# A change to a kernel

A Trainium2 kernel in raw Bass. Each change is traced through the code before it is run; then its result is given, and at the end why.

## The inputs

From the reference program:

~~~python
D_MODEL = 1024
BATCH = 1
SEQ = 256
DEPTH = 1
N_HEADS = 8
HEAD_DIM = 64
ATTN_WIDTH = N_HEADS * HEAD_DIM
ROPE_THETA = 10000.0
MOBA_BLOCK = 256
MOBA_TOPK = 3
Q_CHUNK = 64
SSM_GROUP_SIZE = 16
SSM_GROUPS = 32
SSM_WIDTH = SSM_GROUPS * SSM_GROUP_SIZE
SSM_STATE = 64
DT_MIN = 0.001
DT_MAX = 0.1
IN_WIDTH = SSM_WIDTH + 3 * ATTN_WIDTH + 2 * D_MODEL
N_EXPERTS = 32
TOP_K = 4
D_FF = D_MODEL
SWIGLU_ALPHA = 1.702
SWIGLU_LIMIT = 7.0
MOE_BLOCK = 128
NORM_EPS = 1e-6
NEG_INF = -1e30
DEPTH_2 = 2
NEG_INF_2 = -1e30
TINY = 1e-30
D_FF_2 = 2816
Q_BLOCK = 128
MLA_HEADS = 8
MLA_NOPE = 64
MLA_ROPE = 32
MLA_V = 64
MLA_Q_LORA = 256
MLA_KV_LORA = 128
GLA_HEADS = 4
GLA_DK = 64
GLA_DV = 128
GLA_GATE_RANK = 16
GLA_GATE_TAU = 16.0
GLA_CHUNK = 64
NSA_HEADS = 16
NSA_KV_GROUPS = 4
NSA_HEAD_DIM = 64
NSA_CMP_LEN = 32
NSA_CMP_STRIDE = 16
NSA_CMP_HIDDEN = 128
NSA_SEL_LEN = 64
NSA_TOP_N = 16
NSA_WINDOW = 512
NSA_Q_BLOCK = 64
NSA_FORCE_SCORE = 1e4
HY_IN = sum(HY_SPLITS)
def setup_inputs(seed=0):
    out = dict(first_inputs(seed))
    for name, value in second_inputs(seed + 1).items():
        if name != "x":
            out[name + "_2"] = value
    return out
def setup_inputs(seed=0):
    import zlib
    import numpy as np
    out = dict(_drawn_inputs(seed))
    spreads = {}
    factors = {'ffn_post_g': 3.179,
     'ssm_lam_re': 200.0,
     'b_gate': 8.0,
     'b_up': 8.0,
     'b_down': 8.0,
     'ffn_norm_2': 3.745,
     'mix_norm_2': 3.271,
     'mla_q_norm_2': 8.0,
     'mla_kv_norm_2': 8.0,
     'gla_b_a_2': 3.35,
     'gla_out_norm_2': 7.688,
     'nsa_pos_k_2': 21.42,
     'final_norm_2': 22.846,
     'nsa_pos_v_2': 23.142,
     'ssm_c_re': 4.657}
    for name, (base, spread) in spreads.items():
        noise = np.random.default_rng([zlib.crc32(name.encode()), seed]).standard_normal(out[name].shape)
        drawn = base * np.exp(spread * noise) if base else spread * noise
        out[name] = jnp.asarray(drawn.astype(out[name].dtype))
    for name, factor in factors.items():
        out[name] = (out[name] * factor).astype(out[name].dtype)
    return out
~~~

## The kernel

This version passes the check below. Parts that the changes do not touch are left out, as marked.

~~~python
from contextlib import ExitStack
import numpy as np
import concourse.bass as bass
from concourse import mybir
F32 = mybir.dt.float32
F32R = mybir.dt.float32r
BF16 = mybir.dt.bfloat16
I32 = mybir.dt.int32
ALU = mybir.AluOpType
ACT = mybir.ActivationFunctionType
AX_X = mybir.AxisListType.X
P = 128
S = 256
TT = S // P
D = 1024
KT = D // P
# ... lines 17 to 21 left out
DFF = 1024
# ... lines 23 to 26 left out
STEP_WIDTH = 2 * STEP_GATE + STEP_TILES * D
MOE_SLOTS = 64
MOE_STEPS = 2
MOE_COLS = 512
MOE_PIECE = 4096
# ... lines 32 to 49 left out
HEADS, HD = 8, 64
# ... lines 51 to 90 left out
SIGNALS = """small_loaded step_dve step_act step_pool
 cond_loaded x_loaded cond_sig cond_ready ada_ready ada_rows ada_landed1 ada_landed2 qkv_landed qkv_half gcol_ready gcol_done wide_ready wide_read
# ... lines 93 to 100 left out
 moe_bias moe_head
# ... lines 102 to 116 left out
    def wait(self, at=None):
# ... lines 118 to 125 left out
class Batch:
    def __init__(self, q, k, v, out, low=None, first=True, last=True, gate=None, cmp=None):
        self.q, self.k, self.v, self.out, self.low, self.first, self.last, self.gate, self.cmp = q, k, v, out, low, first, last, gate, cmp
# ... lines 129 to 181 left out
    before = list(order)
# ... lines 183 to 262 left out
    r, bank = k["ada_r"][:, g, :], k["ps"][(4, 0, 1)[g]]
    bias, gain = (k["ring"][it.slot][:, at + i * 512:at + (i + 1) * 512] for i in range(2))
    dve.wait_ge(s["ada_ready"], 3 + KT * g)
    vs.mark(dve.tensor_tensor(r, bank, bias, ALU.add))
    vs.wait()
    plus, times = (((64, 128), None), (None, (0, 64)), ((0, 64), (64, 128)))[g]
    if plus:
        lo, hi = plus
        vs.mark(dve.scalar_tensor_tensor(out=r[lo:hi, :], in0=r[lo:hi, :], scalar=1.0, in1=gain[lo:hi, :], op0=ALU.add, op1=ALU.mult))
    if times:
        lo, hi = times
        vs.mark(dve.tensor_tensor(r[lo:hi, :], r[lo:hi, :], gain[lo:hi, :], ALU.mult))
    vs.wait()
    dve.drain().then_inc(s["ada_rows"], 1)
def ada_columns_tensor(k, pe):
    s = k["sig"]
    pe.wait_ge(s["ada_rows"], 1)
    for c in range(4):
        mm = pe.matmul(k["ps"][6][:, 4 * c:4 * c + 4], k["ada_r"][:, 0, c * P:(c + 1) * P], con(k, "ident")[:, 0:P:32], start=True, stop=True)
    mm.then_inc(s["gcol_ready"], 1)
def ada_columns_vector(k, dve):
    s = k["sig"]
    dve.wait_ge(s["gcol_ready"], 1)
    dve.tensor_copy(k["gcol"][:, :], k["ps"][6][:, 0:16]).then_inc(s["gcol_done"], 1)
def modulation(k, kt):
    at = 4 * (kt % 4) + kt // 4
# ... lines 289 to 295 stand in the diff
    pe.wait_ge(s["ada_rows"], g + 2)
    if i == 1:
        pe.wait_ge(s["wide_read"], 1)
    sel = con(k, "ident")[:, 32 * c:32 * c + 1].to_broadcast([P, P])
    pe.matmul(k["ps"][wide_bank(i)][:, :], sel, k["ada_r"][:, g + 1, :], start=True, stop=True).then_inc(s["wide_ready"], 1)
def ada_wide_scalar(k, act, i):
    s = k["sig"]
    g, c = WIDE_ROWS[i]
    at = (2 + 2 * g) * D + c * 512
    act.wait_ge(s["wide_ready"], i + 1)
    act.activation(k["rows"][:, at:at + 512], k["ps"][wide_bank(i)][:, :], ACT.Copy).then_inc(s["wide_read"], 1)
def angles_vector(k, dve):
    s = k["sig"]
    vs = k["vs"]
    vs.mark(dve.tensor_copy(k["posf"][:, :], k["posi"][:, :]))
    vs.wait()
    ang, turns, tmp = k["rope"][:, 0, :], k["rope"][:, 1, :], k["rope"][:, 2, :]
    for name, col, freq, w in ANGLES:
        lo, hi = ANGLE_AT[name]
        vs.mark(dve.tensor_scalar(ang[:, lo:hi], con(k, freq), k["posf"][:, col:col + 1], None, ALU.mult))
    vs.wait()
    reduce_angle(dve, vs, ang, turns)
    fold_quarter(dve, vs, ang, tmp, turns)
    dve.drain().then_inc(s["angles_ready"], 1)
def reduce_angle(dve, vs, ang, turns):
# ... lines 321 to 341 left out
def norm_stats_scalar(k, act, i):
    s = k["sig"]
    for t in range(TT):
        act.wait_ge(s["x_ready"], 2 * i + t + 1)
        act.activation(k["xn"][:, t, :], k["x"][:, t, :], ACT.Square, accum_out=k["ss"][:, t:t + 1]).then_inc(s["sumsq"], 1)
# ... lines 347 to 350 left out
def stream_squares_scalar(k, act, i):
    s = k["sig"]
    for t in range(TT):
        act.wait_ge(s["x_ready"], stream_at(i) + 3 + t)
        act.activation(k["xn"][:, t, :], k["x"][:, t, :], ACT.Square, accum_out=k["ss"][:, t:t + 1]).then_inc(s["sumsq"], 1)
    act.wait_ge(s["meansq"], i + 1)
    act.activation(k["ss"][:, 2:4], k["ss"][:, 2:4], ACT.Sqrt).then_inc(s["root"], 1)
def token_scale_vector(k, dve, i, squared=False):
    s, vs = k["sig"], k["vs"]
    dve.wait_ge(s["sumsq"], 2 * i + 2)
    dve.tensor_scalar(k["ss"][:, 2:4], k["ss"][:, 0:2], 1.0 / D, EPS, ALU.mult, ALU.add).then_inc(s["meansq"], 1)
# ... lines 362 to 418 left out
def norm_rows_vector(k, dve, i):
# ... lines 420 to 422 left out
    dve.tensor_scalar(k["ss"][:, 2:4], k["ss"][:, 0:2], 1.0 / D, EPS, ALU.mult, ALU.add).then_inc(s["meansq"], 1)
# ... lines 424 to 426 left out
    for t in range(TT):
        dve.tensor_scalar(k["xn"][:, t, :], k["x"][:, t, :], k["ss"][:, 4 + t:5 + t], None, ALU.mult).then_inc(s["xn_ready"], 1)
# ... lines 429 to 446 left out
def norm_turn_tensor(k, pe, i):
    s = k["sig"]
    pe.wait_ge(s["xn_ready"], 2 * i + 2)
    for b in range(4):
        for kk in range(2):
            for t in range(TT):
                kt = 2 * b + kk
                mm = pe.transpose(k["ps"][b][:, (kk * 2 + t) * P:(kk * 2 + t + 1) * P], k["xn"][:, t, kt * P:(kt + 1) * P], con(k, "ident"))
# ... lines 455 to 686 left out
def angles_of(k, q):
    if q == 1:
        scratch = k["rows"][:, 0:2 * D]
# ... lines 690 to 768 left out
def ssm_tensor(k, pe):
# ... lines 770 to 814 left out
    for j in range(SSM_TILES):
# ... lines 816 to 821 left out
        if 11 <= j < 13:
            ada_wide_tensor(k, pe, j - 11)
# ... lines 824 to 855 left out
def rows_turn_tensor(k, pe, jobs):
    s = k["sig"]
    pe.wait_ge(s["rows_dve"], 2)
    pe.wait_ge(s["wide_read"], 2)
# ... lines 860 to 909 left out
def out_bank(k, u, single):
    return k["ps"][6] if single else k["ps"][6 + u.pair % 2]
def attend_tensor(k, pe, batches, out_free=None, between=None, after=None, fill=None, single=False):
    s = k["sig"]
    fill = fill or {}
    mask, ident = k["mask_b"][:, 0, :], k["mask_b"][:, 1, :]
    def masks(u, banks):
        ends = [[banks[side][:, lo + keys - P:lo + keys] for side in range(2)] for lo, keys in ((0, P), (P, S))]
        if u.q(0, 0).shape[0] == HD:
            for end in ends:
                for half in range(2):
                    for side in range(2):
                        rows = slice(HD * side, HD * (side + 1))
                        mm = pe.matmul(end[side][:, HD * half:HD * (half + 1)], k["mask_h"][rows, half, :], ident[rows, rows], start=False, stop=True, skip_group_check=True)
# ... lines 924 to 942 left out
    def weigh(u):
        pe.wait_ge(s["pT_copied"], u.n + 1)
        if single and u.pair - u.first_pair >= 1:
            pe.wait_ge(s["o_copied"], u.pair)
        elif u.first and u.pair - u.first_pair >= 2:
# ... lines 948 to 950 left out
        elif u.first and out_free is not None:
            pe.wait_ge(*out_free)
        o = out_bank(k, u, single)
        end = u.last and u.cmp is None
        for side in range(2):
            pe.matmul(o[HD * side:HD * (side + 1), 0:S], u.v(side, 0), k["probT"][:, u.n % 2, side, 0:S], start=u.first, stop=False)
# ... lines 957 to 966 left out
    for n, u in enumerate(batches):
        if n + 2 < len(batches):
            if ("score", n + 2) in fill:
                fill["score", n + 2]()
            score(batches[n + 2])
        if ("turn", n) in fill:
            fill["turn", n]()
# ... lines 974 to 976 left out
        if after is not None and n in after:
            after[n]()
    if "weigh" in fill:
        fill["weigh"]()
    weigh(batches[-1])
def attend_vector(k, dve, batches, ending=None, fill=None, between=None):
# ... lines 983 to 1011 left out
    for n, u in enumerate(batches):
        normalise(u)
        if fill is not None and n in fill:
            fill[n]()
# ... lines 1016 to 1025 left out
def attend_scalar(k, act, batches, ending=None, single=False):
# ... lines 1027 to 1040 left out
    def out(u):
        act.wait_ge(s["o_ready"], u.pair + 1)
        act.activation(u.out, out_bank(k, u, single)[:, 0:S], ACT.Copy).then_inc(s["o_copied"], 1)
# ... lines 1044 to 1071 left out
def nsa_batches(k):
    out = []
    for h in range(0, NSA_H, 2):
        g, at = h // (NSA_H // NSA_G), 3 * h
        for br, (kT, v) in enumerate(((k["ksT"], k["nkv"]), (k["kwT"], k["nwv"]))):
            quad = 32 * (h // 2 % 4)
            out.append(Batch(
# ... lines 1079 to 1081 left out
                out=k["cat_hi"][:, h // 2, :], low=k["cat_lo"][:, h // 2, :], first=br == 0, last=br == 1,
# ... lines 1083 to 1118 left out
def rows_split_high(k, act, name, rows):
    act.activation(k[name + "_hi"][:, :, :], rows, ACT.Copy).then_inc(k["sig"]["in_w_hi"], 1)
def rows_split_low(k, dve, name, rows):
    s = k["sig"]
    dve.wait_ge(s["in_w_hi"], MERGE_AT[name])
    low_part(dve, k[name + "_lo"][:, :, :], rows, k[name + "_hi"][:, :, :]).then_inc(s["in_w_lo"], 1)
# ... lines 1125 to 1135 left out
def merge_part_tensor(k, pe, p):
    s = k["sig"]
    i, r = divmod(p, 3)
    rows = "m" if r < 2 else ("ys", "ya")[i % 2]
    if r == 0 and i >= 2:
        pe.wait_ge(s["merged"], 2 * i - 2)
    if p == 9:
        pe.wait_ge(s["heads_T_act"], 4)
        pe.wait_ge(s["heads_T_dve"], 4)
    if p == 2:
        pe.wait_ge(s["o_copied"], 4)
    merge_split_ready(k, pe, "hT" if r < 2 else rows)
    merge_split_ready(k, pe, p)
    hi, lo = merge_high(k, p), merge_low(k, p)
    for kk in range(4):
        kt = 4 * (r % 2) + kk if r < 2 else kk
        w = [part[:, kk * 512:(kk + 1) * 512] for part in (hi, lo)]
        for t in range(TT):
            if p < 2 and t == 0:
                if p == 1:
                    pe.matmul(k["ps"][merge_bank(0, 0, 0)][:, :], k["m_hi"][:, kt, 0:P], w[1], start=False, stop=kk == 3)
                continue
            h = [k[f"{rows}_{part}"][:, kt, t * P:(t + 1) * P] for part in ("hi", "lo")]
            mm = split_product(pe, k["ps"][merge_bank(i, r // 2, t)][:, :], h, w, kt == 0, kk == 3 and r > 0)
    mm.then_inc(s["merge_ready"], 1)
def first_gate_tensor(k, pe, p, rows, low):
    s = k["sig"]
    pe.wait_ge(s["in_w_hi"], MERGE_AT[p])
    if rows == "m_lo":
        pe.wait_ge(s["in_w_lo"], MERGE_AT["hT"])
# ... lines 1166 to 1172 stand in the diff
def first_gate_fill(k, pe):
    def lows():
        for p in range(2):
            first_gate_tensor(k, pe, p, "m_lo", False)
    return {
        ("turn", 0): lambda: first_gate_tensor(k, pe, 0, "m_hi", False),
        ("score", 3): lambda: first_gate_tensor(k, pe, 1, "m_hi", False),
        ("turn", 3): lows,
        "weigh": lambda: first_gate_tensor(k, pe, 0, "m_hi", True)}
def merge_turn_tensor(k, pe, c):
    s = k["sig"]
    pe.wait_ge(s["merged"], 4 * c + 4)
    for b in range(2):
        for kk in range(2):
            for t in range(TT):
                lo = (4 * c + 2 * b + kk) * P
                mm = pe.transpose(k["ps"][b][:, (2 * kk + t) * P:(2 * kk + t + 1) * P], k["xn"][:, t, lo:lo + P], con(k, "ident"))
        mm.then_inc(s["heads_T"], 1)
def merge_turned_scalar(k, act, c):
    s = k["sig"]
    for b in range(2):
        act.wait_ge(s["heads_T"], 4 + 2 * c + b + 1)
        for kk in range(2):
            ins = act.activation(cat_part(k, 0, 4 * c + 2 * b + kk), k["ps"][b][:, kk * S:(kk + 1) * S], ACT.Copy)
        ins.then_inc(s["heads_T_act"], 1)
# ... lines 1198 to 1212 left out
def merge_gated_vector(k, dve, i):
# ... lines 1214 to 1216 left out
    for t in range(TT):
        dve.wait_ge(s["merge_sig"], 2 * i + t + 1)
        m, branch = k["msig"][:, t, :], k["ps"][merge_bank(i, 1, t)][:, :]
        row = k["xn"][:, t, c * 512:(c + 1) * 512]
# ... lines 1221 to 1375 left out
def post_norm_vector(k, dve, src, done, base, row):
    s, vs = k["sig"], k["vs"]
    def gained(u):
        half, t = divmod(u, 2)
        dve.wait_ge(done, u + 1)
        g = k["rows"][:, row * D + half * 512:row * D + (half + 1) * 512]
        vs.mark(dve.tensor_tensor(k["xn"][:, t, half * 512:(half + 1) * 512], src(half, t), g, ALU.mult))
    for u in range(3):
        gained(u)
    dve.wait_ge(done, 4)
    vs.mark(dve.tensor_tensor(k["ss"][:, 0:2], k["ss4"][:, :, 0], k["ss4"][:, :, 1], ALU.add))
    vs.wait()
    dve.tensor_scalar(k["ss"][:, 2:4], k["ss"][:, 0:2], 1.0 / D, EPS, ALU.mult, ALU.add).then_inc(s["post_mean"], 1)
    gained(3)
    dve.wait_ge(s["post_root"], base + 1)
    vs.mark(dve.reciprocal(k["ss"][:, 4:6], k["ss"][:, 2:4]))
    vs.wait()
    for t in range(TT):
        dve.scalar_tensor_tensor(out=k["x"][:, t, :], in0=k["xn"][:, t, :], scalar=k["ss"][:, 4 + t:5 + t], in1=k["x"][:, t, :], op0=ALU.mult, op1=ALU.add).then_inc(s["x_ready"], 1)
def moe_norm_scalar(k, act):
    s = k["sig"]
    for u in range(4):
        t, half = divmod(u, 2)
        act.wait_ge(s["moe_done"], u + 1)
        act.activation(k["junk"][:, :], k["total"][:, t, half * 512:(half + 1) * 512], ACT.Square, accum_out=k["ss4"][:, t, half:half + 1]).then_inc(s["post_square"], 1)
        act.wait_ge(s["post_square"], 4 + u + 1)
    act.wait_ge(s["post_mean"], 2)
    act.activation(k["ss"][:, 2:4], k["ss"][:, 2:4], ACT.Sqrt).then_inc(s["post_root"], 1)
def moe_norm_vector(k, dve):
    s, vs = k["sig"], k["vs"]
    def cols(half):
        return slice(half * 512, (half + 1) * 512)
    def gained(t, half):
        dve.wait_ge(s["moe_done"], 2 * t + half + 1)
# ... lines 1410 to 1415 stand in the diff
    vs.mark(dve.tensor_tensor(k["ss"][:, 0:2], k["ss4"][:, :, 0], k["ss4"][:, :, 1], ALU.add))
    vs.wait()
    dve.tensor_scalar(k["ss"][:, 2:4], k["ss"][:, 0:2], 1.0 / D, EPS, ALU.mult, ALU.add).then_inc(s["post_mean"], 1)
    gained(0, 1)
    dve.wait_ge(s["post_root"], 2)
    vs.mark(dve.reciprocal(k["ss"][:, 4:6], k["ss"][:, 2:4]))
    vs.wait()
    added(0, 0)
    added(1, 0)
    gained(1, 1)
    vs.wait()
    added(0, 1)
    added(1, 1)
class Unit:
    def __init__(self, n, p, at, width):
        self.n, self.p, self.at, self.width, self.light = n, p, at, width, width == 32
        self.first = self.last = None
class Event:
    def __init__(self, v, unit, i):
        self.v, self.unit, self.i = v, unit, i
        self.gate_parts = ((0, 2), (1, 3)) if unit.light else ((2 * i,), (2 * i + 1,))
        self.down_parts = (4, 5) if unit.light else (4 + i,)
        self.turn_at = self.down_at = v + 1
        self.begins, self.ends = i == 0, unit.light or i == 1
MOE_SECOND = 2
# ... lines 1441 to 1461 left out
def moe_plan():
    units, events, plan = [], [], []
    for a in range(MOE_SWEEPS):
        new, done = len(units), len(events)
        for p, kind in enumerate(MOE_KINDS):
# ... lines 1467 to 1471 left out
            for u, i in order:
                e = Event(len(events), u, i)
                u.first, u.last = e.v if e.begins else u.first, e.v
# ... lines 1475 to 1486 left out
def moe_stream():
# ... lines 1488 to 1497 left out
    first = [piece for piece in out if piece[:2] == (0, 0)]
    return first + [piece for piece in out if piece not in first], last
# ... lines 1500 to 1548 left out
def router_stats_scalar(k, act):
    s = k["sig"]
    for t in range(TT):
        act.wait_ge(s["x_ready"], 2 + t + 1)
        act.activation(k["xn"][:, t, :], k["x"][:, t, :], ACT.Square, accum_out=k["ss"][:, t:t + 1]).then_inc(s["sumsq"], 1)
# ... lines 1554 to 1560 left out
def router_stats_vector(k, dve):
# ... lines 1562 to 1572 left out
    dve.tensor_scalar(k["ss"][:, 2:4], k["ss"][:, 0:2], 1.0 / D, EPS, ALU.mult, ALU.add).then_inc(s["meansq"], 1)
# ... lines 1574 to 1579 left out
    u = MOE_PLAN[0].units[0]
    for t in range(TT):
        ins = dve.tensor_scalar(k["ones"][:, t, 0:MOE_SLOTS], con(k, "time", u.at, u.at + MOE_SLOTS), k["place"][:, t, FIRST_EXPERT:FIRST_EXPERT + 1],
                                k["ss"][:, 4 + t:5 + t], ALU.is_equal, ALU.mult)
    ins.then_inc(k["sig"]["moe_ones"], 1)
def router_tensor(k, pe):
    s = k["sig"]
    for t in range(TT):
        pe.wait_ge(s["x_ready"], 2 + t + 1)
        if t == 1:
            pe.wait_ge(s["gcol_done"], 4)
        for b in range(2):
            for kk in range(4):
                kt = 4 * b + kk
                mm = pe.transpose(k["ps"][2 * t + b][:, kk * P:(kk + 1) * P], k["x"][:, t, kt * P:(kt + 1) * P], con(k, "ident"))
            mm.then_inc(s["xT_ready"], 1)
    pe.wait_ge(s["gcol_done"], 3)
    for t in range(TT):
        pe.wait_ge(s["hT_act"], 2 + t + 1)
        pe.wait_ge(s["hT_dve"], 2 + t + 1)
        for kt in range(KT):
            c = kt % 4
            mm = pe.matmul(k["ps"][4 + t][32 * c:32 * c + 32, 0:P], k["wr"][:, kt * E:(kt + 1) * E], k["hT"][:, kt, t * P:(t + 1) * P], start=kt < 4, stop=kt >= 4)
        mm.then_inc(s["router_pe"], 1)
    for t in range(TT):
# ... lines 1605 to 1610 stand in the diff
        pe.matmul(bank[:, 2 * E:3 * E], k["one_row"][:, :], k["chosen"][:, t, :], start=t == 0, stop=t == TT - 1)
    for t in range(TT):
        for j in range(3):
            mm = pe.matmul(k["ps"][7][j * E:(j + 1) * E, 0:1], k["chosen"][:, t, :], k["one_row"][:, 0:1], start=t == 0, stop=t == TT - 1)
    mm.then_inc(s["router_pe"], 1)
    bank = k["ps"][5]
    pe.matmul(bank[:, 0:E], con(k, "before"), k["chosen"][:, 0, :], start=True, stop=True)
    pe.matmul(bank[:, E:2 * E], con(k, "before"), k["chosen"][:, 1, :], start=True, stop=False)
    pe.matmul(bank[:, E:2 * E], k["one_row"][:, :], k["chosen"][:, 0, :], start=False, stop=True).then_inc(s["router_pe"], 1)
    pe.wait_ge(s["router_dve"], ROUTER_DVE["keys_ready"])
    pe.matmul(k["ps"][7][0:1, E:2 * E], con(k, "expert")[0:E, :], k["perm"][0:E, :], start=True, stop=True)
# ... lines 1622 to 1627 stand in the diff
            mm = pe.transpose(k["ps"][3][0:E, (2 * kind + t) * P:(2 * kind + t + 1) * P], rows[:, t, :], con(k, "ident"))
    mm.then_inc(s["router_pe"], 1)
def sort_sums_tensor(k, pe):
    s = k["sig"]
    pe.wait_ge(s["router_dve"], ROUTER_DVE["weights_T_done"])
    for kind in range(2):
        for t in range(TT):
            mm = pe.matmul(k["ps"][2][:, (2 * kind + t) * E:(2 * kind + t + 1) * E], k["wT"][0:E, kind, t * P:(t + 1) * P], k["perm"][0:E, :], start=True, stop=True)
    mm.then_inc(s["router_pe"], 1)
def bias_tensor(k, pe):
    s = k["sig"]
    pe.wait_ge(s["bias_loaded"], 64)
    for t in range(TT):
        for half in range(2):
            mm = pe.matmul(k["ps"][6 - 2 * t + half][:, :], k["wT"][0:E, 1, t * P:(t + 1) * P], k["b_down"][0:E, half * 512:(half + 1) * 512], start=True, stop=True)
        mm.then_inc(s["y_init"], 1)
def router_vector(k, dve):
    s, vs = k["sig"], k["vs"]
    dve.wait_ge(s["router_pe"], ROUTER_PE["router_ready"])
    lg = k["logits"]
    dve.wait_ge(s["gcol_done"], 4)
    vs.wait()
    for t in range(TT):
        vs.mark(dve.scalar_tensor_tensor(out=lg[:, t, :], in0=k["ps"][6][:, t * E:(t + 1) * E], scalar=k["ss"][:, 4 + t:5 + t], in1=k["router_c"][:, :], op0=ALU.mult, op1=ALU.add))
    vs.wait()
# ... lines 1653 to 1683 left out
        vs.mark(dve.scalar_tensor_tensor(out=k["place"][:, t, :], in0=k["ps"][5][:, t * E:(t + 1) * E], scalar=1.0, in1=k["chosen"][:, t, :], op0=ALU.add, op1=ALU.mult))
# ... lines 1685 to 1687 left out
    vs.mark(dve.tensor_scalar(k["place"][:, :, :], k["place"][:, :, :], 1.0, None, ALU.subtract))
# ... lines 1689 to 1711 left out
def bias_split_vector(k, dve):
# ... lines 1713 to 1715 left out
    b, r, parts = k["b_gu"], k["b_rest"], k["b_parts"]
# ... lines 1717 to 1725 left out
    dve.tensor_copy(parts[hi, :], r[hi, :]).then_inc(s["moe_bias"], 1)
# ... lines 1727 to 1812 left out
def moe_tensor(k, pe, sweep, part="whole"):
    s = k["sig"]
    plan = MOE_PLAN[sweep]
    def gate_up(e, between):
# ... lines 1817 to 1836 left out
        if v == 0:
            pe.wait_ge(s["moe_bias"], 1)
# ... lines 1839 to 1848 left out
    def down(e):
# ... lines 1850 to 1857 left out
        for f in range(4):
# ... lines 1859 to 1864 left out
            for c, piece in enumerate(w):
                lo = j * P + (32 * (2 * c + h) if u.light else MOE_SLOTS * h)
                hid = k["moe_hT"][v % 4][:, lo:lo + u.width]
                for half in range(2):
                    at = f * D + half * 512
# ... lines 1870 to 2018 left out
def moe_scalar(k, act, sweep, part="whole", ends=False):
# ... lines 2020 to 2022 left out
    def gathered(g):
        q = max(g - 1, 0)
        lo, hi = gather_columns(g)
        if q >= 2:
            act.wait_ge(s["moe_gu"], units[2 * (q - 1)].first)
# ... lines 2028 to 2077 left out
def moe_ahead(k, sp, n):
    a, p, j = MOE_STREAM[n]
    sp.dma_start(k["pieces"][n][:, :], k["src"]["moe"][MOE_PIECES * FIRST_EXPERT + j, :, :]).then_inc(k["moe_landed"][n], 16)
# ... lines 2081 to 2120 left out
def ffn_tensor(k, pe, q, nxt=None):
# ... lines 2122 to 2167 left out
    def down(m):
# ... lines 2169 to 2174 left out
        def product(ff, t, half):
            acts = [ffn_acts(k, part, m)[:, ff, t * P:(t + 1) * P] for part in ("act_hi", "act_lo")]
            at = ff * D + half * 512
# ... lines 2178 to 2324 left out
def final_vector(k, dve):
    s, vs = k["sig"], k["vs"]
    dve.wait_ge(s["late_loaded"], 48)
    def gained(u):
# ... lines 2329 to 2331 left out
        vs.mark(dve.tensor_tensor(k["xn"][:, t, cols], k["x"][:, t, cols], k["final_row"][:, cols], ALU.mult))
    def mean(t):
# ... lines 2334 to 2336 left out
        dve.tensor_scalar(k["ss"][:, 2 + t:3 + t], k["ss"][:, t:t + 1], 1.0 / D, EPS, ALU.mult, ALU.add).then_inc(s["meansq"], 1)
    def finish(t):
# ... lines 2339 to 2341 left out
        dve.tensor_scalar(k["xn"][:, t, :], k["xn"][:, t, :], k["ss"][:, 4 + t:5 + t], None, ALU.mult).then_inc(s["xn_ready"], 1)
# ... lines 2343 to 2460 left out
def mla_turn_jobs(k):
    jobs, reads = [], []
    for b in range(4):
        for rows, dst in ((k["mq"], k["mqT"][0:MLA_QK, 2 * b:2 * b + 2, :].rearrange("p a b -> p (a b)")), (k["mk"], k["mkT"][b][0:MLA_QK, :])):
            jobs.append([(rows[:, t, h * MLA_QK:(h + 1) * MLA_QK], MLA_QK, ((h - 2 * b) * 2 + t) * P) for h in (2 * b, 2 * b + 1) for t in range(TT)])
            reads.append((dst, MLA_QK, 2 * S, *([MLA_QK ** -0.5] if rows is k["mq"] else [])))
# ... lines 2467 to 2672 left out
def nsa_query_rows(k, eng, steps, t, done, tmp):
    cos, sin = angle(k, k["cos"], f"b{t}"), angle(k, k["sin"], f"b{t}")
    rope_rotate(eng, steps, k["xn"][:, t, :].rearrange("p (h x) -> p h x", h=NSA_H), k["nq"][:, t, :].rearrange("p (h x) -> p h x", h=NSA_H),
                NSA_H, HD // 2, cos, sin, tmp)
    eng.drain().then_inc(done, 1)
def nsa_key_rows(k, eng, steps, t, w, done, tmp):
    cos, sin = angle(k, k["cos"], f"b{t}"), angle(k, k["sin"], f"b{t}")
    kd = k["kd"][:, t, w, :, :, :]
    rows = (k["nkv"], k["nwv"])[w]
    rope_rotate(eng, steps, kd[:, :, 0, :], rows[:, t, 0:NSA_G * HD].rearrange("p (h x) -> p h x", h=NSA_G), NSA_G, HD // 2, cos, sin, tmp)
# ... lines 2683 to 2689 left out
def nsa_turn_jobs(k):
# ... lines 2691 to 2696 left out
    four(lambda c, t: k["xn"][:, t, c * P:(c + 1) * P], k["nqT"], 8, HD ** -0.5)
# ... lines 2698 to 2850 left out
def program(nc, src, out):
    ctx = ExitStack()
    with ctx:
# ... lines 2854 to 2863 left out
        def place(stack, name, shape, dt=F32):
            t = stack.enter_context(nc.sbuf_tensor(name, shape, dt))
            k[name] = t
            return t
        a = ExitStack()
        front = [place(a, f"piece{i}", [P, MOE_PIECE]) for i in (3, 5, 6, 7, 4)]
        place(a, "b_parts", [P, 4 * DFF // 2], BF16)
# ... lines 2871 to 2881 left out
        behind = place(ctx, "behind_ring", [P, 5 * MOE_PIECE + DFF - 3 * SLOT])
        place(ctx, "x", [P, TT, D])
# ... lines 2884 to 2892 left out
        place(ctx, "xn", [P, TT, D])
# ... lines 2894 to 2937 left out
        place(one, "rows", [P, 6 * D])
        k["qk"] = k["rows"][:, 0:2 * D].rearrange("p (t d) -> p t d", t=TT)
# ... lines 2940 to 2957 left out
        place(a, "table", [P, 4, 2, SSM_Q, S])
        place(a, "ssm_r", [P, 2, 2, 2, S])
        a.close()
        tables = [k["table"][:, q, :, :, :].rearrange("p a b c -> p (a b c)") for q in range(4)]
        k["tmp_dve_mix"], k["tmp_pool"] = (tables[q].rearrange("p (a b) -> p a b", a=4) for q in range(2))
        k["ssm_sig"] = tables[2][:, 0:1024].rearrange("p (a b) -> p a b", a=2)
        a = ExitStack()
        merge_rooms.append(place(a, "merge_room2", [P, 2048], F32R)[:, :])
        place(a, "ya_lo", [P, 4, S], F32R)
        merge_rooms.append(place(a, "merge_room3", [P, 2048], F32R)[:, :])
        place(a, "ys_hi", [P, 4, S], F32R)
        a.close()
        k["merge_rooms"] = merge_rooms
        a = ExitStack()
        place(a, "qkT", [P, 8, S])
        place(a, "yaT", [P, 4, S])
        place(a, "prob", [P, 2, 2, 3 * P])
        place(a, "probT", [P, 2, 2, 3 * P])
        place(a, "msig", [P, 2, 512])
        place(a, "cat0", [P, 2, 4, S], F32R)
        place(a, "ya_hi", [P, 4, S], F32R)
        k["qT"], k["kT"] = k["qkT"][:, 0:4, :], k["qkT"][:, 4:8, :]
        a.close()
        mix.close()
        first = dict(k)
# ... lines 2983 to 2990 stand in the diff
        k["b_down"] = k["xeT"][:, 1, :, :].rearrange("p a b -> p (a b)")
        for name in ("logits", "wexp", "chosen", "place", "over", "level"):
            place(moe, name, [P, TT, E])
        place(moe, "wr", [P, KT * E])
        k["moe_hT"] = [work[:, 1280:1536], work[:, 1536:1792], k["moe_hT_2"][:, :], k["wr"][:, :]]
        place(moe, "cum", [P, TT * E])
        place(moe, "router_c", [P, E])
        place(moe, "top8", [P, TT, 8])
        for name in ("keys", "perm", "most"):
            place(moe, name, [P, E])
        place(moe, "perm_b", [P, E], BF16)
        place(moe, "counts", [P, 4])
        place(moe, "order", [P, E], I32)
        place(moe, "crowded", [P, 1], I32)
        k["moe_gate"], k["moe_sg"], k["moe_up"] = work[:, 0:256], work[:, 256:512], work[:, 512:768]
        k["junk_row"] = work[:, 0:1024]
        k["moe_h"] = work[:, 768:1280].rearrange("p (a b) -> p a b", a=2)
        k["y_sb"], k["shareT"] = work[:, 1792:2304], work[:, 2304:2560]
        k["lgT"] = work[:, 512:768]
        k["wT"] = k["y_sb"].rearrange("p (a b) -> p a b", a=2)
        k["pieces"] = over_mix + [front[0], front[4]] + front[1:4] + [over_rows]
        k["total"] = k["hT"][:, :, :].rearrange("p a b -> p (a b)").rearrange("p (t d) -> p t d", t=TT)
        moe.close()
        one.close()
        k["ring"] = first["ring"] = ring
        first.update({n: k[n] for n in ("b_down", "b_gu", "b_rest", "b_parts", "logits", "wexp", "wT", "chosen", "place", "over", "level", "cum", "top8", "keys", "wr", "router_c", "lgT",
# ... lines 3017 to 3057 left out
        second["rsig"], second["rsig2"] = k["xn"][:, :, 0:512], k["xn"][:, :, 512:1024]
# ... lines 3059 to 3077 left out
        f = first
# ... lines 3079 to 3085 left out
        moba, mla, nsa = moba_batches(f), mla_batches(second), nsa_batches(third)
        qk_jobs = [[(k["xn"][:, t, (2 * b + c) * P:(2 * b + c + 1) * P], P, (2 * c + t) * P) for c in range(2) for t in range(TT)] for b in range(4)]
        qk_reads = [(f["qkT"][:, 2 * b:2 * b + 2, :].rearrange("p a b -> p (a b)"), P, 2 * S, *([HD ** -0.5] if b < 2 else [])) for b in range(4)]
        qkv_dst = [f["qk"][:, :, 0:512], f["qk"][:, :, 512:1024], f["v"]]
        mix_bank = lambda half, t: k["ps"][4 + 2 * half + t][:, :]
        @block.sync
        def _(sp):
            def stream(items):
                for it in items:
                    if it.free is not None:
                        sp.wait_ge(*it.free)
                    name, i = it.src
                    if isinstance(it, Part):
                        sp.dma_start(k["ring"][it.slot][:, it.at:it.at + it.width], src[name][i, :, it.lo:it.lo + it.width]).then_inc(it.sem, 16)
                        continue
                    sp.dma_start(k["ring"][it.slot][:, 0:it.width], src[name][i, :, 0:it.width]).then_inc(k["landed"][it.slot], 16)
            s = k["sig"]
            sp.dma_start(f["cond"][:, 2 * KT:3 * KT], src["c"]).then_inc(s["cond_loaded"], 16)
            sp.dma_start(k["posi"][:, :], src["pos"]).then_inc(s["small_loaded"], 16)
            sp.dma_start(k["consts"][:, :], src["consts"]).then_inc(s["small_loaded"], 16)
            sp.dma_start(k["params"][:, :], src["params"]).then_inc(s["small_loaded"], 16)
            sp.dma_start(k["x"][:, :, :], src["x"].rearrange("o (t p) d -> p (o t) d", p=P)).then_inc(s["x_loaded"], 16)
            stream(before)
            sp.wait_ge(s["merge_ready"], 12)
            for j in range(3):
# ... lines 3111 to 3123 stand in the diff
            sp.wait_ge(s["out_ready"], 12)
            sp.dma_start(k["final_row"][:, :], src["final_norm"]).then_inc(s["late_loaded"], 16)
            for t in range(TT):
                sp.wait_ge(k["sig"]["xn_ready"], 2 * 8 + t + 1)
                sp.dma_start(out.rearrange("o (t p) d -> p (o t) d", p=P)[:, t, :], k["xn"][:, t, :]).then_inc(k["sig"]["stored"], 16)
            sp.wait_ge(k["sig"]["stored"], 16 * TT)
        @block.scalar
        def _(act):
            s = k["sig"]
            for each in (k, f, second, third):
                each["acs"] = Steps(act, s["step_act"]) if each is k else k["acs"]
            cond_scalar(f, act)
            act.wait_ge(s["small_loaded"], 48)
            ssm_prep_scalar(f, act, 0)
            act.wait_ge(s["x_loaded"], 16)
            act.drain().then_inc(s["x_ready"], 2)
            norm_stats_scalar(k, act, 0)
            ssm_prep_scalar(f, act, 1)
            ssm_turns_scalar(f, act, 0)
            angles_scalar(f, act)
            ssm_turns_scalar(f, act, 1)
            ssm_trig_scalar(f, act, 0)
            ssm_trig_scalar(f, act, 1)
            ssm_turns_scalar(f, act, 2)
            ssm_turns_scalar(f, act, 3)
            first_norm_scalar(f, act)
            ssm_trig_scalar(f, act, 2)
            act.wait_ge(s["proj_ready"], 1)
            act.activation(f["uT"][:, 0:2, :].rearrange("p a b -> p (a b)"), k["ps"][0][:, :], ACT.Copy).then_inc(s["proj_act"], 1)
            ssm_trig_scalar(f, act, 3)
            act.wait_ge(s["proj_ready"], 2)
            act.activation(f["uT"][:, 2:4, :].rearrange("p a b -> p (a b)"), k["ps"][1][:, :], ACT.Copy).then_inc(s["proj_dve"], 1)
            rows_read_scalar(f, act, qkv_dst, 0)
            gelu_scalar(f, act, 0)
            rows_read_scalar(f, act, qkv_dst, 1)
            gelu_scalar(f, act, 1)
            for i in range(2):
                ada_wide_scalar(f, act, i)
            rows_read_scalar(f, act, qkv_dst, 2)
            gelu_scalar(f, act, 2)
            gelu_scalar(f, act, 3)
            act.activation(f["m_hi"][:, :, :], k["hT"][:, :, :], ACT.Copy).then_inc(s["in_w_hi"], 1)
            glu_scalar(f, act)
# ... lines 3167 to 3180 stand in the diff
            ffn_weights_high(k, act, 0, 0, 0)
            ffn_scalar(k, act, 0, gain["ffn", 0], lambda: in_weights_high(second, act, HY_IN, 0, 0))
            for half in range(2):
                ffn_norm_scalar(second, act, 3, gain["mix", 0], half)
            in_weights_high(second, act, HY_IN, 0, 1)
            in_weights_high(second, act, HY_IN, 1, 0)
            stream_squares_scalar(k, act, 3)
            in_weights_high(second, act, HY_IN, 1, 1)
            hy_read(second, act, 0, 0)
            for t in range(TT):
                lora_squares_scalar(second, act, t)
            lora_root_scalar(second, act)
            hy_read(second, act, 0, 1)
            turned_copy(second, act, True, lora_rows(second, 0)[1], 4, HY_T + 2)
            turned_copy(second, act, True, lora_rows(second, 2)[1], 6, HY_T + 4)
            in_weights_high(second, act, HY_IN, 2, 0)
            gla_soft_scalar(second, act)
            in_weights_high(second, act, HY_IN, 2, 1)
            lora_read(second, act, 0, 0)
            gla_exp_scalar(second, act)
            hy_read(second, act, 0, 2)
            in_weights_high(second, act, HY_IN, 3, 0)
            lora_read(second, act, 0, 1)
            in_weights_high(second, act, HY_IN, 3, 1)
            turned_copy(second, act, True, gla_heads(second, 1)[1], 5, HY_T + 6)
# ... lines 3206 to 3247 left out
        def _(dve):
# ... lines 3249 to 3259 left out
            ssm_mix_vector(f, dve)
            ada_vector(f, dve, 0)
            ada_columns_vector(f, dve)
            first_norm_vector(f, dve)
            ssm_mix_ends_vector(f, dve)
            dve.drain().then_inc(s["ssm_prep_dve"], 1)
            ssm_angles(f, dve, 2)
            k["vs"].mark(dve.tensor_copy(k["mask_b"][:, 0, :], con(k, "causal")))
            k["vs"].mark(dve.tensor_copy(k["mask_b"][:, 1, :], con(k, "ident")))
            k["vs"].mark(dve.tensor_copy(k["mask_h"][:, :, :].rearrange("p a b -> p (a b)"), con(k, "causal_keys")))
            ssm_angles(f, dve, 3)
            ssm_first_vector(f, dve)
            ssm_vector(f, dve, range(0, 11))
            ada_vector(f, dve, 1)
            ssm_vector(f, dve, range(11, 16))
            ada_vector(f, dve, 2)
            ssm_skip(f, dve, 3)
            for t in range(TT):
                dve.wait_ge(*((s["proj_act"], 3) if t == 0 else (s["proj_dve"], 3)))
                rope_rotate(dve, k["vs"], k["xn"][:, t, :].rearrange("p (h x) -> p h x", h=16), f["qk"][:, t, :].rearrange("p (h x) -> p h x", h=16), 16, 32,
                            angle(k, k["cos"], f"a{t}"), angle(k, k["sin"], f"a{t}"), f["tmp_dve_mix"])
                dve.drain().then_inc(s["rows_dve"], 1)
            ssm_gate_vector(f, dve, 0)
            turn_read(f, dve, qk_reads, 0, 1)
            ssm_gate_vector(f, dve, 1)
# ... lines 3285 to 3290 stand in the diff
            sort_vector(f, dve)
            sweeps_vector(f, dve)
            moe_norm_vector(f, dve)
            ffn_weights_low(k, dve, 0, 0, 0)
            ffn_vector(k, dve, 0, gain["ffn", 0])
            in_weights_low(second, dve, HY_IN, 0, 0)
            for u in range(3):
                ffn_add_vector(k, dve, 0, u)
            ffn_norm_vector(second, dve, 3, gain["mix", 0], 0)
            ffn_add_vector(k, dve, 0, 3)
            ffn_norm_vector(second, dve, 3, gain["mix", 0], 1)
            in_weights_low(second, dve, HY_IN, 0, 1)
            in_weights_low(second, dve, HY_IN, 1, 0)
            token_scale_vector(k, dve, 3)
            in_weights_low(second, dve, HY_IN, 1, 1)
            hy_read(second, dve, 1, 0)
            lora_norm_vector(second, dve)
            turned_copy(second, dve, False, rank_rows(second)[1], 7, HY_T + 1)
            turned_copy(second, dve, False, lora_rows(second, 1)[1], 5, HY_T + 3)
            gla_gate_vector(second, dve)
            in_weights_low(second, dve, HY_IN, 2, 0)
            hy_read(second, dve, 1, 1)
            in_weights_low(second, dve, HY_IN, 2, 1)
            for t in range(TT):
                lora_read(second, dve, 1, t)
# ... lines 3316 to 3332 left out
            attend_vector(second, dve, mla, lambda: gla_turned_vector(second, dve), fill={0: lambda: gla_out_vector(second, dve)},
# ... lines 3334 to 3373 left out
            nsa_key_rows(third, dve, k["vs"], 1, 1, s["rows_dve"], k["tmp_dve"])
            nsa_turn_read(third, dve, 9, 1)
            attend_vector(third, dve, nsa)
            out_weights_low(third, dve, NSA_OUT, 1)
            for u in range(2):
                out_add_vector(third, dve, 8, u)
            ffn_weights_low(k, dve, 3, 0, 0)
            out_add_vector(third, dve, 8, 2)
            ffn_weights_low(k, dve, 3, 0, 1)
            ffn_norm_vector(k, dve, 7, gain["ffn", 3], 0)
            out_add_vector(third, dve, 8, 3)
            ffn_vector(k, dve, 3, gain["ffn", 3])
            final_vector(k, dve)
        @block.tensor
        def _(pe):
            s = k["sig"]
            for name, ahead in (("down_done", 2),):
                pe.drain().then_inc(s[name], ahead)
            norm_turn_tensor(k, pe, 0)
            pe.wait_ge(s["cond_ready"], 1)
            for j in range(3):
                ada_tensor(f, pe, j)
            ada_columns_tensor(f, pe)
            pe.wait_ge(s["hT_act"], 2)
            pe.wait_ge(s["hT_dve"], 2)
# ... lines 3399 to 3408 stand in the diff
            gather_tensor(f, pe, 0)
            sort_tensor(f, pe)
            sweeps(f, pe, moe_tensor)
            stream_turn_tensor(k, pe, 2, 0)
            ffn_tensor(k, pe, 0, nxt=3)
            in_first_tensor(second, pe, HY_IN)
            for t in range(TT):
                hy_project_tensor(second, pe, 0, t, (1,))
            hy_project_tensor(second, pe, 1, 0, (0,))
            pe.wait_ge(s["proj_act"], HY_BASE // 2 + 1)
            pe.wait_ge(s["proj_dve"], HY_BASE // 2 + 1)
            turn_one(second, pe, rank_rows(second)[0], 7)
            hy_project_tensor(second, pe, 1, 0, (1,))
            pe.wait_ge(s["lora_n"], 4)
            for c in range(3):
                turn_one(second, pe, lora_rows(second, c)[0], 4 + c)
            gla_gate_tensor(second, pe)
            hy_project_tensor(second, pe, 1, 1)
            lora_tensor(second, pe, 0)
            hy_project_tensor(second, pe, 2, 0)
            lora_tensor(second, pe, 1)
            hy_project_tensor(second, pe, 2, 1)
            pe.wait_ge(s["proj_act"], HY_BASE // 2 + 2)
            pe.wait_ge(s["proj_dve"], HY_BASE // 2 + 2)
            pe.wait_ge(s["lora_act"], 4)
# ... lines 3434 to 3461 left out
            attend_tensor(second, pe, mla, (s["gla_out"], 2), last_heads, fill={("score", 2): last_turned},
                          after={2: lambda: gla_turn_tensor(second, pe), 3: first_products})
# ... lines 3464 to 3510 left out
            attend_tensor(third, pe, nsa, (s["cmp_kT_read"], 2), window_keys, after={
# ... lines 3512 to 3532 left out
def on_rows(a, rows=P):
# ... lines 3534 to 3536 left out
def expert_pieces(gate, up, down_):
# ... lines 3538 to 3540 left out
    rows = down_.reshape(n, MOE_STEPS, 4, P, D).transpose(0, 1, 3, 2, 4).reshape(n, MOE_STEPS, P, MOE_PIECE)
    return np.concatenate([gate_up, rows], axis=1).reshape(n * MOE_PIECES, P, MOE_PIECE)
def ffn_pieces(gate, up, down_):
# ... lines 3544 to 3546 left out
    return np.concatenate([gate_up, down_.reshape(n, STEP_TILES, P, D).transpose(0, 2, 1, 3).reshape(n, P, -1)], axis=2)
# ... lines 3548 to 3579 left out
def layout(a):
# ... lines 3581 to 3613 left out
    arr["final_norm"] = np.broadcast_to(a["final_norm_2"], (P, D))
    rows = lambda v: np.repeat(v.reshape(4, 512), 32, axis=0)
    none = np.ones(D, np.float32)
    gains = np.stack([none, w["mix_pre_g"], w["mix_post_g"], none, w["ffn_pre_g"], w["ffn_post_g"]]).reshape(3, ADA_GROUP)
    arr["ada"] = np.zeros((9, P, SLOT), np.float32)
    for g in range(3):
# ... lines 3620 to 3623 left out
        arr["ada"][3 * g + 2, :, 2 * ADA_GROUP:ADA_TAIL] = np.concatenate([rows(a["ada_b"][0][cols]), rows(gains[g])], axis=1)
# ... lines 3625 to 3632 left out
    arr["b_gu"] = np.stack([w["b_gate"].reshape(E, 4, 256), w["b_up"].reshape(E, 4, 256)], axis=2).reshape(E, -1)
# ... lines 3634 to 3647 left out
    kcv = np.stack([part[1].reshape(D, NSA_G, HD), part[2].reshape(D, NSA_G, HD)], axis=2).reshape(D, 512)
# ... lines 3649 to 3654 left out
def kernel(**inputs):
# ... lines 3656 to 3660 left out
    out = nc.dram_tensor("out", (1, S, D), F32, kind="ExternalOutput").ap()
# ... lines 3662 to 3664 left out
~~~

## The check

Each version is built for the chip and then run in the instruction-level simulator with its race detector on. The run must end, and the outputs must be finite and agree with the reference within bounds. A version can fail by a data race, a semaphore race, a deadlock, NaN or inf, wrong values, a read of memory that it has not written, or a refusal by the build. The simulator fills memory that was never written with NaN and refuses most reads of bytes that still belong to an earlier tile.

## Change 1, to the kernel above

~~~diff
--- before.py
+++ after.py
@@ -289,7 +289,7 @@
     return k["gcol"][:, at + 2:at + 3], k["gcol"][:, at:at + 1]
 WIDE_ROWS = ((0, 0), (0, 1), (1, 2), (1, 3))
 def wide_bank(i):
-    return (0, 0, 6, 7)[i]
+    return (0, 0, 0, 1)[i]
 def ada_wide_tensor(k, pe, i):
     s = k["sig"]
     g, c = WIDE_ROWS[i]
@@ -1166,7 +1166,7 @@
     if low:
         pe.wait_ge(s["in_w_lo"], MERGE_AT[p])
     if p == 0 and rows == "m_hi" and not low:
-        pe.wait_ge(s["wide_read"], 4)
+        pe.wait_ge(s["wide_read"], 2)
     w = merge_low(k, p) if low else merge_high(k, p)
     for kk in range(4):
         pe.matmul(k["ps"][merge_bank(0, 0, 0)][:, :], k[rows][:, 4 * p + kk, 0:P], w[:, kk * 512:(kk + 1) * 512], start=p == 0 and rows == "m_hi" and not low and kk == 0, stop=False)
@@ -1410,6 +1410,7 @@
         vs.mark(dve.tensor_tensor(k["xn"][:, t, cols(half)], k["total"][:, t, cols(half)], k["rows"][:, 5 * D + half * 512:5 * D + (half + 1) * 512], ALU.mult))
     def added(t, half):
         dve.scalar_tensor_tensor(out=k["x"][:, t, cols(half)], in0=k["xn"][:, t, cols(half)], scalar=k["ss"][:, 4 + t:5 + t], in1=k["x"][:, t, cols(half)], op0=ALU.mult, op1=ALU.add).then_inc(s["x_ready"], 1)
+    dve.wait_ge(s["wide_read"], 4)
     gained(0, 0)
     gained(1, 0)
     dve.wait_ge(s["post_square"], 8)
@@ -1605,6 +1606,8 @@
         pe.wait_ge(s["router_dve"], ROUTER_DVE[f"folded_read {t}"])
         mm = pe.matmul(k["ps"][6][:, t * E:(t + 1) * E], k["lgT"][:, t * P:(t + 1) * P], con(k, "fold"), start=True, stop=True)
     mm.then_inc(s["router_pe"], 1)
+    for i in (2, 3):
+        ada_wide_tensor(k, pe, i)
     pe.wait_ge(s["router_dve"], ROUTER_DVE["chosen"])
     bank = k["ps"][6]
     for t in range(TT):
@@ -1622,6 +1625,7 @@
     pe.matmul(k["ps"][7][0:1, 2 * E:3 * E], k["counts"][0:E, 0:1], k["perm"][0:E, :], start=True, stop=True).then_inc(s["router_pe"], 1)
 def sort_tensor(k, pe):
     s = k["sig"]
+    pe.wait_ge(s["wide_read"], 4)
     pe.wait_ge(s["router_dve"], ROUTER_DVE["weights_ready"])
     for kind, rows in enumerate((k["place"], k["wtok"])):
         for t in range(TT):
@@ -2983,8 +2987,8 @@
         moe = ExitStack()
         over_mix = [place(moe, "piece0", [P, MOE_PIECE])]
         a = ExitStack()
-        place(a, "b_gu", [P, 2 * DFF])
-        place(a, "b_rest", [P, 2 * DFF])
+        k["b_gu"] = first["rows"][:, 3 * D:5 * D]
+        k["b_rest"] = k["xn"][:, :, :].rearrange("p a b -> p (a b)")
         a.close()
         over_mix += [place(moe, f"piece{i}", [P, MOE_PIECE]) for i in (1, 2)]
         place(moe, "xeT", [P, 2, KT, 2 * MOE_SLOTS])
@@ -3111,13 +3115,13 @@
                 sp.dma_start(f["b_gu"][j * E:(j + 1) * E, :], src["b_gu"]).then_inc(s["bias_loaded"], 16)
             moe_ahead(f, sp, 3)
             moe_ahead(f, sp, 0)
+            moe_ahead(f, sp, 1)
             sp.wait_ge(s["out_ready"], 2)
             moe_ahead(f, sp, 5)
-            sp.wait_ge(s["moe_bias"], 1)
-            moe_ahead(f, sp, 1)
             sp.wait_ge(s["out_ready"], 4)
             moe_ahead(f, sp, 2)
             moe_ahead(f, sp, 4)
+            sp.wait_ge(s["moe_bias"], 1)
             sp.dma_start(f["b_down"][0:E, :], src["b_down"]).then_inc(s["bias_loaded"], 16)
             sweeps_sync(f, sp)
             stream(after)
@@ -3167,14 +3171,14 @@
             turn_read(f, act, qk_reads, 0, 0)
             act.wait_ge(s["rows_dve"], 2)
             merge_split_high(f, act, 1)
-            for i in (2, 3):
-                ada_wide_scalar(f, act, i)
             attend_scalar(f, act, moba, single=True)
             merge_scalar(f, act)
             sqrt_table_scalar(f, act)
             router_weights_scalar(f, act)
             post_norm_scalar(f, act, s["out_ready"], (1, 2, 3, 4), mix_bank, s["post_square"], 0)
             router_stats_scalar(f, act)
+            for i in (2, 3):
+                ada_wide_scalar(f, act, i)
             router_scalar(f, act)
             sweeps_scalar(f, act)
             moe_norm_scalar(f, act)
@@ -3285,6 +3289,7 @@
             attend_vector(f, dve, moba, fill={1: lambda: stream_split_low(f, dve), 2: lambda: merge_split_low(f, dve, 0)})
             merge_vector(f, dve)
             bias_split_vector(f, dve)
+            dve.wait_ge(s["moe_bias"], 1)
             post_norm_vector(f, dve, mix_bank, s["post_square"], 0, 2)
             router_stats_vector(f, dve)
             router_vector(f, dve)
@@ -3399,10 +3404,8 @@
             u_tensor(f, pe, 0)
             ssm_tensor(f, pe)
             rows_turn_tensor(f, pe, qk_jobs)
-            for i in (2, 3):
-                ada_wide_tensor(f, pe, i)
             turned(k, pe, 4)
-            attend_tensor(f, pe, moba, (s["wide_read"], 4), fill=first_gate_fill(f, pe), single=True)
+            attend_tensor(f, pe, moba, (s["wide_read"], 2), fill=first_gate_fill(f, pe), single=True)
             merge_tensor(f, pe)
             router_const_tensor(f, pe)
             router_tensor(f, pe)
~~~

### Trace

1. Hunks in order.
- `wide_bank`: units 2 and 3 move from PSUM banks 6, 7 to 0, 1.
- `first_gate_tensor`: `wide_read` wait 4 becomes 2.
- `moe_norm_vector`: new DVE wait `wide_read` 4.
- `router_tensor`: PE issues wide units 2 and 3 after the fold matmuls.
- `sort_tensor`: new PE wait `wide_read` 4.
- Allocation: `b_gu` becomes `rows[:, 3*D:5*D]`; `b_rest` becomes all of `xn`.
- SP: piece 1 moves ahead of `out_ready` 2; the `moe_bias` wait moves before the `b_down` load.
- ACT: wide units 2 and 3 move from before attention to after `router_stats_scalar`.
- DVE: new `moe_bias` wait before `post_norm_vector`.
- PE: the early wide calls go; attention's `out_free` becomes `wide_read` 2.

2. Counts of the wide units. `ada_wide_tensor` adds 1 to `wide_ready` per unit and `ada_wide_scalar` adds 1 to `wide_read`. Units 0 and 1 run in the SSM phase, giving 2. Units 2 and 3 bring 3 and 4 in the router. `rows_turn_tensor` already waits `wide_read` 2 before attention, so both changed waits for 2 are met at once. Waits for 4 remain in `sort_tensor` and `moe_norm_vector`, both behind the new producers. The only incrementer is ACT in its strict FIFO, so no alternative increment can meet these waits.

3. Do attention and the first gate lose an order by waiting for 2? Banks 6 and 7 were previously written by PE units 2 and 3, with no wait on a reader of these banks in `ada_wide_tensor` itself. Those writes and their ACT reads are now gone. With `single=True` attention writes bank 6; the first-gate bank is `merge_bank(0, 0, 0)`, whose body is left out, and its only wait on wide rows concerned units 2 and 3. The gate weights keep `in_w_hi` and `in_w_lo` waits. Closed as far as printed.

4. Are banks 0 and 1 free at the new place? `router_tensor` transposes to `ps[2 * t + b]`: t=0 uses 0, 1 and t=1 uses 2, 3. Before the logits matmuls PE waits `hT_act` 3 and 4, and `hT_dve` 3 and 4, which follow the copies out. Unit 2 writes bank 0 and unit 3 bank 1, 512 fp32 columns each, one bank exactly. Each matmul has `start=True`, so stale written-bits do not matter. The `i == 1` wait is not needed for i=3, since it has its own bank. ACT reads bank 0 only after `wide_ready` 3 while PE may write bank 1, a different bank. No collision.

5. Who writes bank 0 or 1 next? The remaining router matmuls use 6, 7, 5; `sort_tensor` uses 3, `sort_sums_tensor` 2, `bias_tensor` 6, 7, 4, 5. The sweep comes after the wait in `sort_tensor`. However `gather_tensor(f, pe, 0)` stands between `router_tensor` and `sort_tensor`, ahead of that wait. Its banks are left out. A write to bank 0 or 1 there would need an order against ACT through the router chain, possibly by a DVE wait on something that ACT does in `router_scalar`. This stays an open risk.

6. Operands of the late matmul. It reads `ada_r[:, 2, :]` and the identity. `ada_rows` reaches 3 when `ada_vector(2)` ends, during the SSM phase. The partitions selected are 64 and 96, where g=2 applies `times = (64, 128)`. The placement of `ada_r` is left out. A tile overlaid by an early piece would be lost; whether `router_const_tensor` reads it is not printed. No printed line reuses it before this matmul.

7. Deadlock test. ACT now waits `wide_ready` 3 after `router_stats_scalar`. PE reaches that increment after `hT_act` 4, `hT_dve` 4, `gcol_done` 4 and the `folded_read` counts. `folded_read` is a DVE count. The `hT_act` increments are in no printed ACT line; the gap after the squares in `router_stats_scalar` is where they would fit, before the new wait. `router_scalar`, now behind the wait, could be needed only if a fold depended on it, and the folds precede the logits that DVE computes. No cycle is seen. In `moe_norm_vector` and `sort_tensor` the count of 4 needs only this step.

8. Destination of the units. For i=2, `at` is 4*D + 1024 = 5*D; for i=3 it is 5*D + 512. Together they cover 5D to 6D. `b_gu` spans 3D to 5D, and `post_norm_vector` reads row 2, 2D to 3D. These are disjoint. The MoE norm reads 5D to 6D after `wide_read` 4. The source columns and rows are unchanged, so the values match.

9. `b_gu` in `rows`. Its width is 2048 = 2*DFF and the loads use 96 partitions. SP issues them after `merge_ready` 12, so every merge product has completed, and attention's matmuls precede them on PE, whose matmuls complete in order. `qk` occupies 0 to 2D only. What occupied 3D to 5D earlier is left out; anything read by those matmuls is finished. Could the piece `over_rows` land on `b_gu` early? It is not among pieces 3, 0, 1, 5, 2, 4 issued ahead, and `sweeps_sync` now comes after `sp.wait_ge(s["moe_bias"], 1)`. Closed for that piece.

10. `b_rest` in `xn`, also 2048 columns. Before it, merge writes `xn` on DVE and `merge_turn_tensor` reads it on PE, each turn incrementing `heads_T`. The DVE count `heads_T_dve` shows that DVE reads turned banks too; the last such read would put both turns before `bias_split_vector`. Those DVE lines are left out. After it, `gained` overwrites `xn`: the final `tensor_copy(parts[hi, :], r[hi, :])` increments `moe_bias`, and the added DVE wait stands before `post_norm_vector`. The DRAIN alone would not be relied on; the semaphore closes it. Whether `post_norm_scalar` squares into `xn` is left out; `moe_norm_scalar` uses `junk`.

11. Piece 1 without `moe_bias`. Its 16 KiB covered the old 8 KiB `b_gu` and 8 KiB `b_rest`. The first half was already DMA-written on 96 partitions after `merge_ready` 12, so it was free there then. The second half was only written by DVE after `merge_vector`. Could `msig` or `cat0` lie there? In the last mix stack `msig` starts 24 KiB past that stack's base, after `qkT` 8, `yaT` 4, `prob` 6, `probT` 6. The second half is 24 to 32 KiB from the mix base. With nothing placed below, `cat0` at 28 KiB would have met the old `b_rest` write too. The offset of the stack is left out, so a small offset remains possible, but a larger one puts `yaT` and probabilities there, dead at that point.

12. Bias semaphore. Three loads give `bias_loaded` 48; `b_down` makes 64. `b_down` remains after `moe_bias` 1, and thus after the split consumed its loads, so its increments cannot fill that wait. It also remains behind `out_ready` 4 for its memory.

13. Weighing. The riskiest new accesses are piece 1 over the former `b_rest` bytes, and bank 0 or 1 against the first gather; either would be a data race, met in that order. Neither is shown by printed lines. The reuse of `xn` is closed by the DVE `moe_bias` wait, and the late gain row by `wide_read` 4. The forecast is a pass, with a data race as the main alternative.

Verdict before the run: it passes the check (chance of passing: 72 in 100).

### Result

The version passed the check.

## Why change 1 passed

A near version failed with a data race:

~~~text
RaceCondition: Single-core race (core 0)
WRITE(xn) without proper synchronization with prior op READ(xn) which is DVE instruction #343, but this WRITE is only synchronized with DVE instructions through #342.
Prior Instruction I-13020 : DVE TensorCopy wait:S[step_dve]>=233 out=[dt.bfloat16@b_parts_set+131072:[[2048, 32], [1, 2048]]] in=[dt.float32@xn_set+131072:[[2048, 32], [1, 2048]]]  update:S[moe_bias]++1
Current Instruction I-13022 : DVE TensorTensor wait:S[post_square]>=1 out=[dt.float32@xn_set:[[2048, 128], [1, 512]]] in=[dt.float32@bank_set+2048:[[4096, 128], [1, 512]], dt.float32@rows_set+2048:[[6144, 128], [1, 512]]] op=AluOpType.mult  update:S[step_dve]++1
~~~

From that version to this one:

~~~diff
--- before.py
+++ after.py
@@ -3122,4 +3122,5 @@
             moe_ahead(f, sp, 2)
             moe_ahead(f, sp, 4)
+            sp.wait_ge(s["moe_bias"], 1)
             sp.dma_start(f["b_down"][0:E, :], src["b_down"]).then_inc(s["bias_loaded"], 16)
             sweeps_sync(f, sp)
@@ -3289,4 +3290,5 @@
             merge_vector(f, dve)
             bias_split_vector(f, dve)
+            dve.wait_ge(s["moe_bias"], 1)
             post_norm_vector(f, dve, mix_bank, s["post_square"], 0, 2)
             router_stats_vector(f, dve)
~~~

The change puts `b_rest` into all of `xn`. `bias_split_vector` still reads it in its last copy, `dve.tensor_copy(parts[hi, :], r[hi, :]).then_inc(s["moe_bias"], 1)`. The next printed writer is `gained` in `post_norm_vector`, on the same engine.

That copy signals `moe_bias`, not `step_dve`, so it is not a `vs.mark` step. The added `dve.wait_ge(s["moe_bias"], 1)` is the printed line that orders the write after it.

The near version lacks this line. Its message names I-13020, reading `xn_set+131072` (partitions 64 to 95), and I-13022, writing all 128 partitions of `xn`, columns 0 to 511. The write was synchronised through DVE #342, while the read was #343. The message gives the rule: the later write must be synchronised with the earlier read, even on one engine. The Trainium skill's Vector page likewise denies that the DRAIN makes a same-engine read-after-write safe; this pair is write-after-read, and the message decides it.

The near version also lacked the SP wait before the `b_down` load. The message does not involve that line, and its effect alone was not run. The late gain row is ordered before its reads by the `wide_read` 4 wait in `moe_norm_vector`; the one in `sort_tensor` holds back PE's later work. The simulator pass settles nothing about the chip.

The trace in hindsight. The forecast was right. Step 10 decided it: it tied the last split copy to `moe_bias` and the added DVE wait to the next write of `xn`, which is the pair in the near version's message. 

Steps 3, 5, 6, 7, 10 and 11 rested partly on left-out lines: `merge_bank`, `gather_tensor`, the place of `ada_r`, the `hT_act` increments, the DVE reads of the turned banks, and the base of the last mix stack. The pass settles, for the simulator, that banks 0 and 1 do not collide with the first gather, that piece 1 may land early, and that the moved ACT wait makes no deadlock.

To carry over. When a buffer is overlaid on one that the same Vector engine soon rewrites, find the semaphore that the last reader increments and check that the next writer waits on it or is otherwise synchronized through that reader; a wait on the step counter does not cover a reader that comes after the last step it counts.
